# A change to a kernel

A Trainium2 kernel in Tile for eight cores. Each change is traced through the code before it is run; then its result is given, and at the end why.

## The inputs

From the reference program:

~~~python
D_MODEL = 1024
BATCH = 1
SEQ = 2048
DEPTH = 1
CHUNK = 64
HEAD_DIM = 64
N_HEADS_A = 8
N_HEADS_B = 8
D_A = N_HEADS_A * HEAD_DIM
D_B = N_HEADS_B * HEAD_DIM
D_MIX = D_A + D_B
N_LEFT_CHUNKS = 8
BAND_CHUNKS = N_LEFT_CHUNKS + 1
REL_CLIP = 128
Q_BLOCK = 128
D_FF = 2816
CONV_WIDTH = 3
LN_EPS = 1e-5
DEEPNORM_ALPHA = (2.0 * DEPTH) ** 0.25
DEEPNORM_BETA = (8.0 * DEPTH) ** -0.25
PROJ_COLS = 3 * D_A + N_HEADS_A + 3 * D_B
SPLITS = (D_A, 2 * D_A, 3 * D_A, 3 * D_A + N_HEADS_A,
          3 * D_A + N_HEADS_A + D_B, 3 * D_A + N_HEADS_A + 2 * D_B)
kernel_name = "hymba_style_fox_chunkband_convffn_deepnorm"
_drawn_inputs = setup_float32
def setup_float32(seed: int = 0) -> dict:
    key = jax.random.key(0)
    ks = jax.random.split(key, 16)
    f32 = jnp.float32
    x = jax.random.normal(ks[0], (BATCH, SEQ, D_MODEL), f32)
    col_scale = np.ones((PROJ_COLS,), np.float32)
    col_scale[2 * D_A:3 * D_A] = DEEPNORM_BETA
    col_scale[SPLITS[5]:] = DEEPNORM_BETA
    w_in = jax.random.normal(ks[1], (DEPTH, D_MODEL, PROJ_COLS), f32) * (D_MODEL ** -0.5) * jnp.asarray(col_scale)
    b_forget = jax.random.uniform(ks[2], (DEPTH, N_HEADS_A), f32, 2.0, 5.0)
    rel_bias = jax.random.normal(ks[3], (DEPTH, N_HEADS_B, 2 * REL_CLIP + 1), f32) * 0.5
    w_out = jax.random.normal(ks[4], (DEPTH, D_MIX, D_MODEL), f32) * (D_MIX ** -0.5) * DEEPNORM_BETA
    ln1_g = 1.0 + 0.05 * jax.random.normal(ks[5], (DEPTH, D_MODEL), f32)
    ln1_b = 0.02 * jax.random.normal(ks[6], (DEPTH, D_MODEL), f32)
    w_up = jax.random.normal(ks[7], (DEPTH, D_MODEL, 2 * D_FF), f32) * (D_MODEL ** -0.5)
    conv_w = jax.random.normal(ks[8], (DEPTH, CONV_WIDTH, 2 * D_FF), f32) * (CONV_WIDTH ** -0.5)
    conv_b = 0.02 * jax.random.normal(ks[9], (DEPTH, 2 * D_FF), f32)
    w_down = jax.random.normal(ks[10], (DEPTH, D_FF, D_MODEL), f32) * (D_FF ** -0.5) * DEEPNORM_BETA
    ln2_g = 1.0 + 0.05 * jax.random.normal(ks[11], (DEPTH, D_MODEL), f32)
    ln2_b = 0.02 * jax.random.normal(ks[12], (DEPTH, D_MODEL), f32)
    return {"x": x, "w_in": w_in, "b_forget": b_forget, "rel_bias": rel_bias, "w_out": w_out,
            "ln1_g": ln1_g, "ln1_b": ln1_b, "w_up": w_up, "conv_w": conv_w, "conv_b": conv_b,
            "w_down": w_down, "ln2_g": ln2_g, "ln2_b": ln2_b}
def setup_float32(seed=0):
    import zlib
    import numpy as np
    out = dict(_drawn_inputs(seed))
    spreads = {}
    factors = {'rel_bias': 7.119, 'conv_b': 6.395, 'ln2_b': 2.892}
    for name, (base, spread) in spreads.items():
        noise = np.random.default_rng([zlib.crc32(name.encode()), seed]).standard_normal(out[name].shape)
        drawn = base * np.exp(spread * noise) if base else spread * noise
        out[name] = __import__('jax').numpy.asarray(drawn.astype(out[name].dtype))
    for name, factor in factors.items():
        out[name] = (out[name] * factor).astype(out[name].dtype)
    return out
def setup_inputs():
    return {k: jnp.asarray(v).astype(jnp.bfloat16) for k, v in setup_float32(0).items()}
~~~

## The kernel

This version passes the check below.

~~~python
import math
import numpy as np
import concourse.bass as bass
import concourse.tile as tile
from concourse import act_sets, mybir
from concourse.kernels.custom_comms.mesh import tile_mesh_allgather_device
from concourse.replica_groups import get_cc_xor_peer_info
F32 = mybir.dt.float32
BF = mybir.dt.bfloat16
I32 = mybir.dt.int32
AF = mybir.ActivationFunctionType
OP = mybir.AluOpType
ALPHA = 2.0 ** 0.25
EPS = 1e-5
GROUPS = [list(range(8))]
N_PAIR = 22
EARLY = 12
EXP_LN_SET = [s.name for s in act_sets.SETS].index("natural_log_exp_and_others")
AXES = ("core_a", "core_b", "hbm")
def input_shard_spec():
    return {
        "rel_bias": (None, AXES, None),
        "b_forget": (None, AXES),
    }
def kernel(tc, ins, outs):
    nc = tc.nc
    x = ins["x"][0]
    w_in = ins["w_in"][0]
    w_out = ins["w_out"][0]
    w_up = ins["w_up"][0]
    w_down = ins["w_down"][0]
    out = outs[0][0]
    pid = nc.partition_id()
    KB = 1024
    pools = []
    def pool(**kw):
        p = tc.tile_pool(**kw)
        pools.append(p)
        return p.__enter__()
    man = pool(name="man", bufs=1)
    cst = pool(name="cst", bufs=1)
    wk = pool(name="wk", bufs=2)
    sf = pool(name="sf", bufs=1)
    ps = pool(name="ps", bufs=1, space=bass.MemoryType.PSUM)
    xT = man.tile([128, 8, 2064], BF, name="xT", offset=0)
    wd_a = man.tile([128, 16, 1024], BF, name="wd_a", offset=0)
    wd_b = man.tile([128, 6, 1024], BF, name="wd_b", offset=33 * KB)
    base = 45 * KB
    QA = man.tile([128, 2048], BF, name="QA", offset=base)
    KA = man.tile([128, 2048], BF, name="KA", offset=base + 4 * KB)
    QB = man.tile([128, 2048], BF, name="QB", offset=base + 8 * KB)
    KBt = man.tile([128, 2048], BF, name="KBt", offset=base + 12 * KB)
    V = man.tile([128, 16, 130], BF, name="V", offset=base + 16 * KB)
    QAs, KAs, QBs, KBs = ([t[:, i * 512:(i + 1) * 512] for i in range(4)] for t in (QA, KA, QB, KBt))
    Vs = [V[:, 4 * i:4 * i + 4, :] for i in range(4)]
    base_p = base + 20 * KB + 256
    n_p = 4
    PAs = [man.tile([128, 16, 128], BF, name=f"PA{i}", offset=base_p + i * 5376) for i in range(n_p)]
    PBs = [man.tile([128, 5, 128], BF, name=f"PB{i}", offset=base_p + i * 5376 + 4096) for i in range(n_p)]
    def tl(t4, i):
        return t4[i // 4][:, (i % 4) * 128:(i % 4) * 128 + 128]
    n_late = N_PAIR - EARLY
    late_bytes = n_late * 4 * KB
    end_p = max(base_p + n_p * 5376, base + late_bytes)
    wu_late = [
        man.tile([128, 8, 2, 128], BF, name=f"wul{i}", offset=base + i * 4 * KB) for i in range(n_late)
    ]
    off = (end_p + 31) // 32 * 32
    wo = man.tile([128, 8, 1024], BF, name="wo", offset=off)
    every = man.tile([128, 8, 1024], BF, name="every", offset=off)
    off += 16 * KB
    wu_early = man.tile([128, 8, 2, EARLY * 128], BF, name="wue", offset=off)
    off += EARLY * 4 * KB
    wq = man.tile([128, 8, 128], BF, name="wq", offset=off)
    wk_ = man.tile([128, 8, 128], BF, name="wk_", offset=off + 2 * KB)
    wv = man.tile([128, 8, 129], BF, name="wv", offset=off + 4 * KB)
    rT = man.tile([128, 8, 130], F32, name="rT", offset=off)
    r2s = [man.tile([128, 1024], F32, name=f"r2f{b}", offset=off) for b in range(2)]
    off += 6176
    ident = cst.tile([128, 128], BF, name="ident")
    nc.gpsimd.memset(ident[:], 0.0)
    nc.gpsimd.affine_select(ident[:], ident[:], pattern=[[-1, 128]], compare_op=OP.not_equal, fill=1.0,
                            base=0, channel_multiplier=1)
    tri = cst.tile([128, 128], F32, name="tri")
    nc.gpsimd.memset(tri[:], 1.0)
    nc.gpsimd.affine_select(tri[:], tri[:], pattern=[[1, 128]], compare_op=OP.is_ge, fill=0.0,
                            base=0, channel_multiplier=-1)
    onesf = cst.tile([128, 128], F32, name="onesf")
    nc.gpsimd.memset(onesf[:], 1.0)
    ones_m = cst.tile([128, 128], BF, name="ones_m")
    nc.gpsimd.memset(ones_m[:], 1.0 / 1024.0)
    mhalf = cst.tile([128, 1], F32, name="mhalf")
    nc.gpsimd.memset(mhalf[:], -0.5)
    eps_t = cst.tile([128, 1], F32, name="eps_t")
    nc.gpsimd.memset(eps_t[:], EPS / (ALPHA * ALPHA))
    bias_n = sf.tile([128, 2176], BF, name="bias_n")
    nc.vector.memset(bias_n[:, 0:512], 0.0)
    nc.scalar.add_instruction(mybir.InstLoadActFuncSet(
        name=nc.get_next_instruction_name(), act_func_set_id=EXP_LN_SET, engine=mybir.EngineType.Activation))
    def wslice(c0, n, reg_mult):
        return w_in[:, bass.ds(pid * reg_mult + c0, n)].rearrange("(k p) c -> p k c", p=128)
    nc.scalar.dma_start(wq[:, :, 0:64], wslice(0, 64, 64))
    nc.scalar.dma_start(wk_[:, :, 0:64], wslice(512, 64, 64))
    nc.scalar.dma_start(wq[:, :, 64:128], wslice(1544, 64, 64))
    nc.scalar.dma_start(wk_[:, :, 64:128], wslice(2056, 64, 64))
    nc.scalar.dma_start(wv[:, :, 128:129], wslice(1536, 1, 1))
    nc.scalar.dma_start(wv[:, :, 0:64], wslice(1024, 64, 64))
    nc.scalar.dma_start(wv[:, :, 64:128], wslice(2568, 64, 64))
    nc.vector.memset(xT[:, :, 0:16], 0.0)
    for h in range(2):
        for kk in range(8):
            nc.sync.dma_start(xT[:, kk, 16 + h * 1024:16 + (h + 1) * 1024],
                              x[h * 1024:(h + 1) * 1024, kk * 128:(kk + 1) * 128], transpose=True)
    bfg = cst.tile([128, 1], BF, name="bfg")
    nc.gpsimd.dma_start(bfg[:], ins["b_forget"][0:1, 0:1].broadcast_to([128, 1]))
    rb_skew = nc.dram_tensor("rb_skew", [128, 400], BF)
    nc.gpsimd.dma_start(rb_skew[:, 0:257], ins["rel_bias"][0].broadcast_to([128, 257]))
    nc.gpsimd.dma_start(rb_skew[:, 257:384], ins["rel_bias"][0, 0:1, 0:127].broadcast_to([128, 127]))
    c_far = cst.tile([128, 1], BF, name="c_far")
    nc.gpsimd.dma_start(c_far[:], ins["rel_bias"][0, 0:1, 256:257].broadcast_to([128, 1]))
    bt_raw = cst.tile([128, 256], BF, name="bt_raw")
    nc.gpsimd.dma_start(bt_raw[:], bass.AP(rb_skew[:, :].tensor, 128, [[399, 128], [1, 256]]))
    BT = cst.tile([128, 256], F32, name="BT")
    nc.gpsimd.tensor_scalar(BT[:], bt_raw[:], c_far[:], None, OP.subtract)
    nc.gpsimd.affine_select(BT[:], BT[:], pattern=[[-1, 256]], compare_op=OP.is_ge, fill=0.0,
                            base=128, channel_multiplier=1)
    nc.gpsimd.memset(BT[64:128, 0:64], -30000.0)
    cwr = cst.tile([44, 4, 128], BF, name="cwr")
    nc.sync.dma_start(cwr[:, 0:3, :], ins["conv_w"][0].rearrange("j (t c) -> t j c", c=128))
    nc.sync.dma_start(cwr[:, 3, :], ins["conv_b"][0].rearrange("(t c) -> t c", c=128))
    lnr = cst.tile([8, 2, 128], BF, name="lnr")
    nc.sync.dma_start(lnr[:, 0, :], ins["ln1_g"][0].rearrange("(t c) -> t c", c=128))
    nc.sync.dma_start(lnr[:, 1, :], ins["ln1_b"][0].rearrange("(t c) -> t c", c=128))
    msk_np = np.ones((8, 128), np.float32)
    msk_np[0] = 0.0
    msk_t = nc.inline_tensor(msk_np, name="halo_mask")
    hmask = cst.tile([128, 1], F32, name="hmask")
    nc.sync.dma_start(hmask[:], msk_t[bass.ds(pid, 1), :].rearrange("a p -> p a"))
    g2 = cst.tile([128, 1024], BF, name="g2")
    b2 = cst.tile([128, 1024], BF, name="b2")
    big = []
    def load(dst, src):
        i = nc.sync.dma_start(dst, src)
        if len(big) >= 2:
            tc.add_manual_dep(i.ins, big[-2].ins.name,
                              mybir.DependencyInfo(mybir.DependencyClass.Sync, mybir.DependencyReason.DATA),
                              reason="pace")
        big.append(i)
    def load_up(f):
        for vg in range(2):
            c0 = vg * 2816 + f * 128
            src = w_up[:, c0:c0 + (256 if f < EARLY else 128)].rearrange("(k p) c -> p k c", p=128)
            if f < EARLY:
                load(wu_early[:, :, vg, f * 128:f * 128 + (256 if f < EARLY else 128)], src)
            else:
                load(wu_late[f - EARLY][:, :, vg, :], src)
    def load_down(f):
        t = wd_a[:, f:f + 2, :] if f < 16 else wd_b[:, f - 16:f - 14, :]
        load(t, w_down[f * 128:(f + 2) * 128, :].rearrange("(k p) c -> p k c", p=128))
    def load_first():
        for c in range(2):
            for hh in range(2):
                load(wo[hh * 64:(hh + 1) * 64, :, c * 512:(c + 1) * 512],
                     w_out[hh * 512:(hh + 1) * 512, c * 512:(c + 1) * 512].rearrange("(r p) c -> p r c", p=64))
        for f in range(0, 8, 2):
            load_up(f)
    def load_second():
        load(g2[:], ins["ln2_g"][0:1, :].broadcast_to([128, 1024]))
        load(b2[:], ins["ln2_b"][0:1, :].broadcast_to([128, 1024]))
        for f in range(0, 8, 2):
            load_down(f)
        for f in range(8, EARLY, 2):
            load_up(f)
            load_down(f)
        for f in range(12, N_PAIR, 2):
            load_down(f)
    cw = cst.tile([128, 4, 44], F32, name="cw")
    ln1 = cst.tile([128, 2, 8], F32, name="ln1")
    def param_transposes():
        cw_ps = ps.tile([128, 4, 64], BF, tag="o", bufs=2, name="cw_ps")
        for j in range(4):
            nc.tensor.transpose(cw_ps[:, j, 0:44], cwr[:, j, :], ident[0:44, 0:44])
        ln_ps = ps.tile([128, 2, 64], BF, tag="o", bufs=2, name="ln_ps")
        for j in range(2):
            nc.tensor.transpose(ln_ps[:, j, 0:8], lnr[:, j, :], ident[0:8, 0:8])
        nc.vector.tensor_scalar(cw[:, :, 0:22], cw_ps[:, :, 0:22], 1.0 / ALPHA, None, OP.mult)
        nc.vector.tensor_copy(cw[:, :, 22:44], cw_ps[:, :, 22:44])
        nc.vector.tensor_copy(ln1[:], ln_ps[:, :, 0:8])
    for i in range(4):
        nc.gpsimd.memset(Vs[i][:, :, 64:65], 1.0)
        nc.gpsimd.memset(Vs[i][:, :, 129:130], 1.0)
        nc.gpsimd.memset(QBs[i][0:64, :], 0.0)
    Fz = cst.tile([128, 16], F32, name="Fz")
    lf = cst.tile([128, 16], F32, name="lf")
    incl = cst.tile([128, 16], F32, name="incl")
    excl = cst.tile([128, 16], F32, name="excl")
    bff = cst.tile([128, 1], F32, name="bff")
    nc.vector.tensor_copy(bff[:], bfg[:])
    fq = cst.tile([128, 2, 70, 16], BF, name="fq")
    nc.vector.memset(fq[:, 0, :, :], 0.0)
    nc.vector.memset(fq[:, 0, 67:70, :], 1.0)
    nc.vector.memset(fq[:, 1, :, :], 0.0)
    nc.vector.memset(fq[:, 1, 64:67, :], -1.0)
    nident = cst.tile([128, 128], BF, name="nident")
    nc.vector.tensor_scalar(nident[:], ident[:], -1.0, None, OP.mult)
    ones16 = cst.tile([128, 16], F32, name="ones16")
    nc.vector.memset(ones16[:], 1.0)
    def qk_mm(i, kk, dq, dk):
        t0 = 16 + i * 512
        nc.tensor.matmul(dq[:], wq[:, kk, :], xT[:, kk, t0:t0 + 512], start=kk == 0, stop=kk == 7)
        nc.tensor.matmul(dk[:], wk_[:, kk, :], xT[:, kk, t0:t0 + 512], start=kk == 0, stop=kk == 7)
    def v_mm(t, kk, dst, first):
        t0 = 16 + t * 128
        nc.tensor.matmul(dst, xT[:, kk, t0:t0 + 128], wv[:, kk, 0:128], start=(kk == 0 and first), stop=kk == 7,
                         skip_group_check=True)
    def qk_out(i, dq, dk):
        nc.scalar.activation(QAs[i][0:64, :], dq[0:64, :], AF.Copy, scale=0.125)
        nc.vector.tensor_copy(KBs[i][:], dk[:])
        nc.scalar.activation(QBs[i][64:128, :], dq[64:128, :], AF.Copy, scale=0.125)
        nc.scalar.copy(KAs[i][0:64, :], dk[0:64, :])
    def v_out(t0, n, src):
        i, u = divmod(t0, 4)
        nc.vector.tensor_copy(Vs[i][:, u:u + n, :].rearrange("p t (a c) -> p t a c", a=2)[:, :, :, 0:64],
                              src.rearrange("p t (a c) -> p t a c", a=2))
    def f_mm(t, kk, dst):
        t0 = 16 + t * 128
        nc.tensor.matmul(dst[:, t % 8:t % 8 + 1], xT[:, kk, t0:t0 + 128], wv[:, kk, 128:129],
                         start=kk == 0 and t % 8 == 0, stop=kk == 7, skip_group_check=True)
    def proj_first():
        s_q = [ps.tile([128, 512], F32, tag="s", bufs=4, name=f"pq{c}") for c in range(2)]
        s_k = [ps.tile([128, 512], F32, tag="s", bufs=4, name=f"pk{c}") for c in range(2)]
        v_d = [ps.tile([128, 512], F32, tag="d", bufs=2, name=f"pv{c}") for c in range(2)]
        f0 = ps.tile([128, 8], F32, tag="o", bufs=2, name="f0")
        lag = 4
        for kk in range(8):
            for c in range(2):
                qk_mm(c, kk, s_q[c], s_k[c])
            if kk >= lag:
                for t in range(8):
                    f_mm(t, kk - lag, f0)
            if kk >= 6:
                for t in range(4):
                    v_mm(t, kk - 6, v_d[0][:, t * 128:(t + 1) * 128], t == 0)
        for kk in range(8 - lag, 8):
            for t in range(8):
                f_mm(t, kk, f0)
        nc.vector.tensor_scalar(Fz[:, 0:8], f0[:], bff[:], None, OP.add)
        for kk in range(2, 8):
            for t in range(4):
                v_mm(t, kk, v_d[0][:, t * 128:(t + 1) * 128], t == 0)
        for kk in range(4):
            for t in range(4):
                v_mm(4 + t, kk, v_d[1][:, t * 128:(t + 1) * 128], t == 0)
        cum_chain(0, 8)
        qk_out(0, s_q[0], s_k[0])
        v_out(0, 4, v_d[0][:].rearrange("p (t c) -> p t c", c=128))
        for kk in range(4, 8):
            for t in range(4):
                v_mm(4 + t, kk, v_d[1][:, t * 128:(t + 1) * 128], t == 0)
        qk_out(1, s_q[1], s_k[1])
        v_out(4, 4, v_d[1][:].rearrange("p (t c) -> p t c", c=128))
    def proj_quarter(i):
        dq = ps.tile([128, 512], F32, tag="d", bufs=2, name=f"pq{i}")
        dk = ps.tile([128, 512], F32, tag="d", bufs=2, name=f"pk{i}")
        for kk in range(8):
            qk_mm(i, kk, dq, dk)
        qk_out(i, dq, dk)
        for t0, n in ((0, 3), (3, 1)):
            v = ps.tile([128, 512], F32, tag="d", bufs=2, name=f"pv{i}{t0}")
            for t in range(n):
                x0 = 16 + (4 * i + t0 + t) * 128
                for kk in range(8):
                    nc.tensor.matmul(v[:, t * 129:(t + 1) * 129], xT[:, kk, x0:x0 + 128], wv[:, kk, :],
                                     start=kk == 0, stop=kk == 7)
            src = v[:, 0:n * 129].rearrange("p (t c) -> p t c", c=129)
            v_out(4 * i + t0, n, src[:, :, 0:128])
            c = 4 * i + t0
            nc.vector.tensor_scalar(Fz[:, c:c + n], src[:, :, 128], bff[:], None, OP.add)
    def cum_chain(c0, n):
        c = slice(c0, c0 + n)
        ab = wk.tile([128, n], F32, name=f"ab{n}", bufs=1)
        nc.scalar.activation(ab[:], Fz[:, c], AF.Abs)
        ex = wk.tile([128, n], F32, name=f"ex{n}", bufs=1)
        nc.scalar.activation(ex[:], ab[:], AF.Exp, scale=-1.0)
        lg = wk.tile([128, n], F32, name=f"lg{n}", bufs=1)
        nc.scalar.activation(lg[:], ex[:], AF.Ln, bias=1.0)
        nc.vector.scalar_tensor_tensor(lf[:, c], Fz[:, c], 0.0, lg[:], OP.min, OP.subtract)
        nc.vector.tensor_tensor_scan(incl[:, c], ones16[:, c], lf[:, c], incl[:, c0 - 1:c0] if c0 else 0.0, OP.mult, OP.add)
        nc.vector.tensor_tensor(excl[:, c], incl[:, c], lf[:, c], OP.subtract)
        c_ps = ps.tile([128, n], F32, tag="o", bufs=2, name="c_ps")
        nc.tensor.matmul(c_ps[:], tri[:], lf[:, c], start=True, stop=False)
        nc.tensor.matmul(c_ps[:], onesf[:], excl[:, c], start=False, stop=True)
        nc.vector.tensor_copy(fq[:, 0, 64, c], c_ps[:])
        r1 = wk.tile([128, n], F32, name=f"r1{n}", bufs=1)
        nc.vector.tensor_tensor(r1[:], c_ps[:], fq[:, 0, 64, c], OP.subtract)
        nc.vector.tensor_copy(fq[:, 0, 65, c], r1[:])
        nc.vector.tensor_tensor(fq[:, 0, 66, c], r1[:], fq[:, 0, 65, c], OP.subtract)
        nc.vector.tensor_copy(fq[:, 1, 67:70, c], fq[:, 0, 64:67, c])
    def augment(i):
        for a, dst, idn in ((0, QAs[i], ident), (1, KAs[i], nident)):
            aug = ps.tile([128, 512], F32, tag="o", bufs=2, name=f"aug{i}{a}")
            for t in range(4):
                nc.tensor.matmul(aug[0:70, t * 128:(t + 1) * 128], fq[:, a, :, i * 4 + t], idn[:],
                                 start=True, stop=True)
            if a == 0:
                nc.vector.tensor_copy(dst[64:70, :], aug[64:70, :])
            else:
                nc.scalar.copy(dst[64:70, :], aug[64:70, :])
    xres = cst.tile([128, 8, 2, 130], BF, name="xres")
    def take_residual(b):
        nc.gpsimd.tensor_copy(xres[:, :, b, :], xT[:, :, bass.ds(pid * 128 + (b * 1024 + 14), 130)])
    ys = [cst.tile([128, 8, 130], BF, name=f"ys{b}") for b in range(2)]
    yr = [cst.tile([128, 8, 130], BF, name=f"yr{b}") for b in range(2)]
    nc.vector.memset(ys[0][:, 0, 0:2], 0.0)
    recs = [cst.tile([128, 8, 2], F32, name=f"recs{b}") for b in range(2)]
    def attention(qt):
        qa = tl(QAs, qt)
        qb = tl(QBs, qt)
        PA = PAs[qt % n_p]
        PB = PBs[qt % n_p]
        for g in range(0, qt + 1, 4):
            n = min(4, qt + 1 - g)
            s = ps.tile([128, 512], F32, tag="s", bufs=4, name="sA")
            for i in range(n):
                kt = g + i
                nc.tensor.matmul(s[:, i * 128:(i + 1) * 128], tl(KAs, kt)[0:70, :], qa[0:70, :],
                                 start=True, stop=True)
            nc.scalar.activation(PA[:, g:g + n, :].rearrange("p a b -> p (a b)"), s[:, 0:n * 128], AF.Exp)
        nc.gpsimd.affine_select(PA[:, qt, :], PA[:, qt, :], pattern=[[1, 128]], compare_op=OP.is_ge, fill=0.0,
                                base=0, channel_multiplier=-1)
        kts = [qt - i for i in range(5) if qt - i >= 0]
        s = ps.tile([128, 512], F32, tag="s", bufs=4, name="sB")
        near = kts[:2]
        for i, kt in enumerate(near):
            nc.tensor.matmul(s[:, i * 128:(i + 1) * 128], tl(KBs, kt), qb,
                             start=True, stop=True)
        nn = len(near) * 128
        nc.vector.tensor_tensor(s[:, 0:nn], s[:, 0:nn], BT[:, 0:nn], OP.add)
        nc.scalar.activation(PB[:, 0:len(near), :].rearrange("p a b -> p (a b)"), s[:, 0:nn], AF.Exp)
        far = kts[2:]
        if far:
            s2 = ps.tile([128, 512], F32, tag="s", bufs=4, name="sB2")
            for i, kt in enumerate(far):
                nc.tensor.matmul(s2[:, i * 128:(i + 1) * 128], tl(KBs, kt), qb,
                                 start=True, stop=True)
            nc.scalar.activation(PB[:, 2:2 + len(far), :].rearrange("p a b -> p (a b)"), s2[:, 0:len(far) * 128], AF.Exp)
        if len(kts) == 5:
            nc.gpsimd.memset(PB[0:64, 4, 64:128], 0.0)
        o = ps.tile([128, 2, 128], F32, tag="d" if qt >= 12 else "o", bufs=2, name="o")
        for kt in range(qt + 1):
            nc.tensor.matmul(o[:, 0, 0:65], PA[:, kt, :], Vs[kt // 4][:, kt % 4, 0:65], start=kt == 0, stop=kt == qt)
        for i, kt in enumerate(kts):
            nc.tensor.matmul(o[:, 1, 0:65], PB[:, i, :], Vs[kt // 4][:, kt % 4, 65:130], start=i == 0, stop=i == len(kts) - 1)
        b, S = divmod(qt, 8)
        rec = recs[b][:, S, :].unsqueeze(2)
        nc.vector.reciprocal(rec, o[:, :, 64:65])
        y = wk.tile([128, 2, 64], BF, name="y")
        nc.vector.scalar_tensor_tensor(y[:], o[:, :, 0:64], 1.0 / ALPHA, rec.broadcast_to([128, 2, 64]),
                                       OP.mult, OP.mult)
        yt = ps.tile([128, 128], BF, tag="o", bufs=2, name="yt")
        nc.tensor.transpose(yt[:], y[:].rearrange("p a b -> p (a b)"), ident[:])
        nc.vector.tensor_copy(ys[b][:, S, 2:130], yt[:])
        if qt < 15:
            b1, S1 = divmod(qt + 1, 8)
            nc.vector.tensor_copy(ys[b1][:, S1, 0:2], yt[:, 126:128])
    R_LO, R_HI, NEG = 1e-20, 1e20, -1e30
    ENGS = [mybir.EngineType.PE, mybir.EngineType.Activation, mybir.EngineType.DVE, mybir.EngineType.Pool, mybir.EngineType.SP]
    bads = {}
    def count_unsafe(b):
        r = recs[b][:].rearrange("p a b -> p (a b)")
        lo = wk.tile([128, 16], F32, name="lo", bufs=1)
        nc.vector.tensor_scalar(lo[:], r, R_LO, None, OP.is_ge)
        cnt = wk.tile([128, 1], F32, name="cnt", bufs=1)
        nc.vector.scalar_tensor_tensor(lo[:], r, R_HI, lo[:], OP.is_le, OP.mult, accum_out=cnt[:])
        tot = ps.tile([1, 1], F32, tag="o", bufs=2, name="tot")
        nc.tensor.matmul(tot[:], cnt[:], onesf[:, 0:1], start=True, stop=True)
        bads[b] = cst.tile([1, 1], I32, name=f"bad{b}")
        nc.vector.tensor_scalar(bads[b][:], tot[:], -1.0, 2048.0, OP.mult, OP.add)
    def f32_halves(t):
        v = t[:].rearrange("p a b -> p (a b)").bitcast(F32)
        return v[:, 0:512], v[:, 512:1024]
    qa_c = sf.tile([128, 128], BF, name="qa_c")
    qb_c = sf.tile([128, 128], BF, name="qb_c")
    mx = sf.tile([128, 4], F32, name="mx")
    nm = sf.tile([128, 1], F32, name="nm")
    pos = sf.tile([128, 3, 16], F32, name="pos")
    lim = sf.tile([128, 3], F32, name="lim")
    rec_s = sf.tile([128, 2, 1], F32, name="rec_s")
    y_s = sf.tile([128, 2, 64], BF, name="y_s")
    def safe_batch(b):
        s_sb, msk = f32_halves(PAs[2])
        col, rest = f32_halves(PAs[3])
        near, identf = rest[:, 0:256], rest[:, 256:384]
        Pn = PAs[1]
        PT = PAs[0]
        nc.gpsimd.iota(col, pattern=[[1, 512]], base=0, channel_multiplier=0,
                       allow_small_or_imprecise_dtypes=True)
        for j, (cm, base_, extra) in enumerate(((1, 1, 0.0), (0, 64, 64.0), (0, -512, 64.0))):
            nc.gpsimd.iota(pos[:, j, :], pattern=[[128, 16]], base=base_, channel_multiplier=cm,
                           allow_small_or_imprecise_dtypes=True)
            if extra:
                nc.vector.tensor_scalar(pos[64:128, j, :], pos[64:128, j, :], extra, None, OP.add)
        nc.vector.tensor_copy(identf, ident[:])
        nats = []
        for i in range(2):
            t = ps.tile([128, 128], F32, tag="o", bufs=2, name="nat")
            nc.tensor.matmul(t[:], BT[:, i * 128:(i + 1) * 128], identf, start=True, stop=True)
            nats.append(t)
        for i in range(2):
            nc.vector.tensor_copy(near[:, (1 - i) * 128:(2 - i) * 128], nats[i][:])
        with tc.For_i(0, 8, 1) as iv:
            qt = iv + 8 * b
            nc.vector.tensor_copy(qa_c[0:70, :], QA[0:70, bass.ds(qt * 128, 128)])
            nc.vector.tensor_copy(qb_c[:], QB[:, bass.ds(qt * 128, 128)])
            nc.vector.memset(bias_n[:], 0.0)
            nc.vector.tensor_copy(bias_n[:, bass.ds(qt * 128, 256)], near)
            o = ps.tile([128, 2, 128], F32, tag="o", bufs=2, name="o_s")
            for a in range(2):
                def logits(g):
                    ks = slice(g * 512, (g + 1) * 512)
                    s_ = ps.tile([128, 512], F32, tag="s", bufs=4, name="s_n")
                    if a == 0:
                        nc.tensor.matmul(s_[:], qa_c[0:70, :], KA[0:70, ks], start=True, stop=True)
                    else:
                        nc.tensor.matmul(s_[:], qb_c[:], KBt[:, ks], start=True, stop=True)
                    nc.vector.tensor_scalar(lim[:], pos[:, :, bass.ds(qt, 1)].rearrange("p a b -> p (a b)"),
                                            -512.0 * g, None, OP.add)
                    nc.vector.tensor_scalar(msk, col, lim[:, a:a + 1], NEG, OP.is_ge, OP.mult)
                    nc.vector.tensor_tensor(s_sb, s_[:], msk, OP.add)
                    if a == 1:
                        nc.vector.tensor_scalar(msk, col, lim[:, 2:3], NEG, OP.is_lt, OP.mult)
                        nc.vector.tensor_tensor(s_sb, s_sb, msk, OP.add)
                        nc.vector.tensor_tensor(s_sb, s_sb, bias_n[:, 128 + g * 512:640 + g * 512], OP.add)
                for g in range(2 * b + 2):
                    logits(g)
                    nc.vector.tensor_reduce(mx[:, g:g + 1], s_sb, mybir.AxisListType.X, OP.max)
                nc.vector.tensor_reduce(nm[:], mx[:, 0:2 * b + 2], mybir.AxisListType.X, OP.max)
                nc.vector.tensor_scalar(nm[:], nm[:], -1.0, None, OP.mult)
                for g in range(2 * b + 2):
                    logits(g)
                    nc.scalar.activation(Pn[:, 4 * g:4 * g + 4, :].rearrange("p a b -> p (a b)"), s_sb, AF.Exp,
                                         bias=nm[:])
                    tp = ps.tile([128, 4, 128], BF, tag="s", bufs=4, name="tp")
                    for j in range(4):
                        nc.tensor.transpose(tp[:, j, :], Pn[:, 4 * g + j, :], ident[:])
                    nc.vector.tensor_copy(PT[:, 4 * g:4 * g + 4, :], tp[:])
                for kt in range(8 * b + 8):
                    nc.tensor.matmul(o[:, a, 0:65], PT[:, kt, :], V[:, kt, a * 65:a * 65 + 65],
                                     start=kt == 0, stop=kt == 8 * b + 7)
            nc.vector.reciprocal(rec_s[:], o[:, :, 64:65])
            nc.vector.scalar_tensor_tensor(y_s[:], o[:, :, 0:64], 1.0 / ALPHA, rec_s[:].broadcast_to([128, 2, 64]),
                                           OP.mult, OP.mult)
            yt = ps.tile([128, 128], BF, tag="o", bufs=2, name="yt_s")
            nc.tensor.transpose(yt[:], y_s[:].rearrange("p a b -> p (a b)"), ident[:])
            nc.vector.tensor_copy(ys[b][:, bass.ds(iv, 1), 2:130].rearrange("p a b -> p (a b)"), yt[:])
        nc.vector.tensor_copy(ys[b][:, 1:8, 0:2], ys[b][:, 0:7, 128:130])
        if b == 0:
            nc.vector.tensor_copy(ys[1][:, 0, 0:2], ys[0][:, 7, 128:130])
    def guard(b):
        n_bad = nc.values_load(bads[b][:], engines=ENGS, min_val=0, max_val=2048)
        with tc.If(n_bad > 0):
            safe_batch(b)
    def exchange(b):
        with tc.collective(replica_groups=GROUPS, shared_outs=[yr[b][:]], sems=1) as cc:
            (recv,) = cc.sems
            inc = cc.remote_dma_broadcast_einops(yr[b][:], ys[b][:], remote_sem=recv,
                                                 rearrange="R p S f -> S p R f")
            cc.wait_inc(recv, inc, acquire=[yr[b][:]])
    def rsqrt(dst, v, shape):
        sh = wk.tile(shape, I32, name=f"rs_i{shape[1]}", bufs=1)
        nc.vector.tensor_scalar(sh[:], v.bitcast(I32), 1, None, OP.logical_shift_right)
        yi = wk.tile(shape, I32, name=f"rs_y{shape[1]}", bufs=1)
        nc.vector.tensor_scalar(yi[:], sh[:], -1.0, float(0x5F3759DF), OP.mult, OP.add)
        cur = yi[:].bitcast(F32)
        for it in range(2):
            a = wk.tile(shape, F32, name=f"rs_a{shape[1]}", bufs=1)
            nc.vector.tensor_tensor(a[:], cur, cur, OP.mult)
            nc.vector.scalar_tensor_tensor(a[:], a[:], -0.5, v, OP.mult, OP.mult)
            nxt = dst if it == 1 else wk.tile(shape, F32, name=f"rs_n{shape[1]}{it}", bufs=1)[:]
            nc.vector.scalar_tensor_tensor(nxt, a[:], 1.5, cur, OP.add, OP.mult)
            cur = nxt
    EPS_S = EPS / (ALPHA * ALPHA)
    x1T = [cst.tile([128, 8, 130], BF, name=f"x1T{b}") for b in range(2)]
    def outproj_ln(b):
        rbf = wk.tile([128, 8, 130], BF, tag="rbf", name="rbf", bufs=1)
        for g in range(3):
            n = 3 if g < 2 else 2
            op = ps.tile([128, 3, 130], F32, tag="o", bufs=2, name="op")
            for i in range(n):
                m = g * 3 + i
                for R in range(8):
                    nc.tensor.matmul(op[:, i, :], wo[:, R, m * 128:(m + 1) * 128], yr[b][:, R, :],
                                     start=R == 0, stop=False)
                nc.tensor.matmul(op[:, i, :], ident[:], xres[:, m, b, :], start=False, stop=True)
            nc.scalar.copy(rT[:, g * 3:g * 3 + n, :], op[:, 0:n, :])
            nc.vector.tensor_copy(rbf[:, g * 3:g * 3 + n, :], op[:, 0:n, :])
        mean = ps.tile([128, 130], F32, tag="o", bufs=2, name="mean")
        for m in range(8):
            nc.tensor.matmul(mean[:], ones_m[:], rbf[:, m, :], start=m == 0, stop=m == 7)
        sq = wk.tile([128, 8, 130], BF, tag="rbf", name="sq", bufs=1)
        for h in range(2):
            hs = slice(4 * h, 4 * h + 4)
            nc.vector.tensor_tensor(rT[:, hs, :], rT[:, hs, :], mean[:].unsqueeze(1).broadcast_to([128, 4, 130]),
                                    OP.subtract)
            nc.scalar.activation(sq[:, hs, :], rT[:, hs, :], AF.Square)
        var = ps.tile([128, 130], F32, tag="o", bufs=2, name="var")
        for m in range(8):
            nc.tensor.matmul(var[:], ones_m[:], sq[:, m, :], start=m == 0, stop=m == 7)
        rstd = wk.tile([128, 130], F32, name="rstd", bufs=1)
        ve = wk.tile([128, 130], F32, name="ve", bufs=1)
        nc.vector.tensor_scalar(ve[:], var[:], EPS_S, None, OP.add)
        rsqrt(rstd[:], ve[:], [128, 130])
        for h in range(2):
            hs = slice(4 * h, 4 * h + 4)
            nc.vector.tensor_tensor(rT[:, hs, :], rT[:, hs, :], rstd[:].unsqueeze(1).broadcast_to([128, 4, 130]),
                                    OP.mult)
            for m in range(4 * h, 4 * h + 4):
                if m % 2:
                    nc.gpsimd.tensor_scalar(x1T[b][:, m, :], rT[:, m, :], ln1[:, 0, m:m + 1], ln1[:, 1, m:m + 1],
                                            OP.mult, OP.add)
                else:
                    nc.scalar.activation(x1T[b][:, m, :], rT[:, m, :], AF.Identity, scale=ln1[:, 0, m:m + 1],
                                         bias=ln1[:, 1, m:m + 1])
        if b == 0:
            nc.vector.tensor_scalar(x1T[b][:, :, 0:2], x1T[b][:, :, 0:2], hmask[:], None, OP.mult)
    def wup_tile(kk, vg, f):
        if f < EARLY:
            return wu_early[:, kk, vg, f * 128:(f + 1) * 128]
        return wu_late[f - EARLY][:, kk, vg, :]
    def wdn_tile(f, n):
        t = wd_a[:, f, :] if f < 16 else wd_b[:, f - 16, :]
        return t[:, n * 512:(n + 1) * 512]
    def load_late():
        for f in range(EARLY, N_PAIR):
            load_up(f)
    LAG = 3
    def peer(arm, r):
        return get_cc_xor_peer_info(arm.logical + r, r, node_id_4=arm.node_id_4).peer_dma_mask
    def ffn(b):
        acc = []
        hs = {}
        def residual():
            for n in range(2):
                acc.append(ps.tile([128, 512], F32, tag="d", bufs=2, name=f"acc{b}{n}"))
                for m in range(4):
                    nc.tensor.matmul(acc[n][:, m * 128:(m + 1) * 128], x1T[b][:, 4 * n + m, 2:130], ident[:],
                                     start=m == 0, stop=False, skip_group_check=True)
        def up(f):
            u = ps.tile([128, 2, 130], F32, tag="s", bufs=4, name="u")
            for vg in range(2):
                for kk in range(8):
                    nc.tensor.matmul(u[:, vg, :], wup_tile(kk, vg, f), x1T[b][:, kk, :], start=kk == 0, stop=kk == 7)
            t = wk.tile([128, 2, 128], F32, name="cv", bufs=3)
            for vg in range(2):
                ch = vg * 22 + f
                nc.scalar.activation(t[:, vg, :], u[:, vg, 2:130], AF.Identity, scale=cw[:, 2, ch:ch + 1],
                                     bias=cw[:, 3, ch:ch + 1])
                nc.vector.scalar_tensor_tensor(t[:, vg, :], u[:, vg, 1:129], cw[:, 1, ch:ch + 1], t[:, vg, :],
                                               OP.mult, OP.add)
                nc.vector.scalar_tensor_tensor(t[:, vg, :], u[:, vg, 0:128], cw[:, 0, ch:ch + 1], t[:, vg, :],
                                               OP.mult, OP.add)
            ge = wk.tile([128, 128], F32, name="ge", bufs=3)
            nc.scalar.activation(ge[:], t[:, 1, :], AF.Gelu_apprx_tanh)
            h = wk.tile([128, 128], BF, name="h", bufs=6)
            nc.vector.tensor_tensor(h[:], t[:, 0, :], ge[:], OP.mult)
            hs[f] = h
        def down(f):
            for n in range(2):
                nc.tensor.matmul(acc[n][:], hs[f][:], wdn_tile(f, n), start=False, stop=f == N_PAIR - 1,
                                 skip_group_check=True)
        for f in range(N_PAIR):
            if b == 0 and f == 13:
                outproj_ln(1)
            up(f)
            if b == 0 and f == 2:
                guard(1)
                exchange(1)
                load_late()
            if f == LAG:
                residual()
            if f >= LAG:
                down(f - LAG)
        if b == 1:
            dummy = wk.tile([128, 1], F32, name="dummy", bufs=1)
            nc.scalar.activation(dummy[:], hs[N_PAIR - 1][:, 0:1], AF.Sqrt, scale=0.0, bias=eps_t[:])
        for f in range(N_PAIR - LAG, N_PAIR):
            down(f)
        r2 = r2s[b]
        st = wk.tile([128, 2, 6], F32, name="st")
        for n in range(2):
            nc.vector.bn_stats(st[:, n, :], acc[n][:])
        mv = wk.tile([128, 2], F32, name="mv")
        nc.vector.bn_aggr(mv[:], st[:].rearrange("p a b -> p (a b)"))
        rstd = wk.tile([128, 1], F32, name="rstd2")
        ot = wk.tile([128, 1024], BF, name="ot", bufs=1)
        if b == 0:
            nc.vector.tensor_scalar(rstd[:], mv[:, 1:2], EPS_S, None, OP.add)
            nc.gpsimd.tensor_tensor(rstd[:], rstd[:], mhalf[:], OP.pow)
            nb = wk.tile([128, 1], F32, name="nb")
            nc.vector.scalar_tensor_tensor(nb[:], mv[:, 0:1], -1.0, rstd[:], OP.mult, OP.mult)
            for n in range(2):
                ns = slice(n * 512, (n + 1) * 512)
                nc.scalar.activation(r2[:, ns], acc[n][:], AF.Identity, scale=rstd[:], bias=nb[:])
            nc.gpsimd.tensor_tensor(r2[:], r2[:], g2[:], OP.mult)
            nc.gpsimd.tensor_tensor(ot[:], r2[:], b2[:], OP.add)
        else:
            nc.scalar.activation(rstd[:], mv[:, 1:2], AF.Sqrt, bias=eps_t[:])
            nc.vector.reciprocal(rstd[:], rstd[:])
            for n in range(2):
                ns = slice(n * 512, (n + 1) * 512)
                nc.vector.scalar_tensor_tensor(r2[:, ns], acc[n][:], mv[:, 0:1], g2[:, ns], OP.subtract, OP.mult)
                nc.vector.scalar_tensor_tensor(ot[:, ns], r2[:, ns], rstd[:], b2[:, ns], OP.mult, OP.add)
        rows = out[b * 1024:(b + 1) * 1024, :].rearrange("(r p) f -> p r f", p=128)
        if b == 0:
            tile_mesh_allgather_device(tc, every[:], ot[:], "R p f -> S p R f", replica_groups=GROUPS)
            nc.sync.dma_start(rows, every[:])
            return
        halves = [slice(0, 512), slice(512, 1024)]
        with tc.collective(replica_groups=GROUPS, shared_outs=[every[:]], sems=2) as cc:
            for arm in tc.SwitchCoreId([mybir.EngineType.Pool]):
                rank = arm.logical % 8
                if rank == 0:
                    cc.wait_entry_barrier(synchronizes=[])
                    total = sum(peer(arm, r).bit_count() for r in range(1, 8))
                    for n in range(2):
                        cc.wait_inc(cc.sems[n], total, acquire=[every[:, 1:8, halves[n]]])
                    continue
                to = get_cc_xor_peer_info(arm.logical, rank, node_id_4=arm.node_id_4)
                for n in range(2):
                    cc.remote_dma(every[:, rank, halves[n]], ot[:, halves[n]], remote_sem=cc.sems[n],
                                  pid=to.peer_pid, routing_id=to.peer_routing_id, dma_engine_mask=to.peer_dma_mask)
        for n in range(2):
            nc.scalar.dma_start(rows[:, 0, halves[n]], ot[:, halves[n]])
            nc.sync.dma_start(rows[:, 1:8, halves[n]], every[:, 1:8, halves[n]])
    with tc.manual_schedule(engines={mybir.EngineType.PE}):
        warm = ps.tile([128, 512], F32, tag="o", bufs=2, name="warm")
        for _ in range(16):
            nc.tensor.matmul(warm[:], ones_m[:], bias_n[:, 0:512], start=True, stop=True)
        proj_first()
    load_first()
    take_residual(0)
    augment(0)
    augment(1)
    for qt in range(8):
        attention(qt)
    count_unsafe(0)
    proj_quarter(2)
    guard(0)
    exchange(0)
    cum_chain(8, 4)
    augment(2)
    take_residual(1)
    load_second()
    param_transposes()
    attention(8)
    attention(9)
    proj_quarter(3)
    cum_chain(12, 4)
    augment(3)
    attention(10)
    attention(11)
    attention(12)
    outproj_ln(0)
    for qt in range(13, 16):
        attention(qt)
    count_unsafe(1)
    ffn(0)
    ffn(1)
    for p in reversed(pools):
        p.__exit__(None, None, None)
~~~

## The check

Each version is built for the chip and then run in the instruction-level simulator with its race detector on. The run must end, and the outputs must be finite and agree with the reference within bounds. A version can fail by a data race, a semaphore race, a deadlock, NaN or inf, wrong values, a read of memory that it has not written, or a refusal by the build. The simulator fills memory that was never written with NaN and refuses most reads of bytes that still belong to an earlier tile. Tile gives a tile its slot at its first write; tiles of one tag take their slots in the order in which the code first writes them, while other ready work may be reordered; a deadlock over slots is found when the kernel is built.

## Change 1, to the kernel above

~~~diff
--- before.py
+++ after.py
@@ -393,6 +393,8 @@
         near, identf = rest[:, 0:256], rest[:, 256:384]
         Pn = PAs[1]
         PT = PAs[0]
+        if b == 1:
+            nc.gpsimd.tensor_copy(cw[:, 3, :], cw[:, 3, :])
         nc.gpsimd.iota(col, pattern=[[1, 512]], base=0, channel_multiplier=0,
                        allow_small_or_imprecise_dtypes=True)
         for j, (cm, base_, extra) in enumerate(((1, 1, 0.0), (0, 64, 64.0), (0, -512, 64.0))):
@@ -418,7 +420,7 @@
             for a in range(2):
                 def logits(g):
                     ks = slice(g * 512, (g + 1) * 512)
-                    s_ = ps.tile([128, 512], F32, tag="s", bufs=4, name="s_n")
+                    s_ = ps.tile([128, 512], F32, tag="d", bufs=2, name="s_n")
                     if a == 0:
                         nc.tensor.matmul(s_[:], qa_c[0:70, :], KA[0:70, ks], start=True, stop=True)
                     else:
@@ -440,7 +442,7 @@
                     logits(g)
                     nc.scalar.activation(Pn[:, 4 * g:4 * g + 4, :].rearrange("p a b -> p (a b)"), s_sb, AF.Exp,
                                          bias=nm[:])
-                    tp = ps.tile([128, 4, 128], BF, tag="s", bufs=4, name="tp")
+                    tp = ps.tile([128, 4, 128], BF, tag="d", bufs=2, name="tp")
                     for j in range(4):
                         nc.tensor.transpose(tp[:, j, :], Pn[:, 4 * g + j, :], ident[:])
                     nc.vector.tensor_copy(PT[:, 4 * g:4 * g + 4, :], tp[:])
@@ -539,6 +541,7 @@
     def ffn(b):
         acc = []
         hs = {}
+        us = {}
         def residual():
             for n in range(2):
                 acc.append(ps.tile([128, 512], F32, tag="d", bufs=2, name=f"acc{b}{n}"))
@@ -550,6 +553,9 @@
             for vg in range(2):
                 for kk in range(8):
                     nc.tensor.matmul(u[:, vg, :], wup_tile(kk, vg, f), x1T[b][:, kk, :], start=kk == 0, stop=kk == 7)
+            us[f] = u
+        def gate(f):
+            u = us.pop(f)
             t = wk.tile([128, 2, 128], F32, name="cv", bufs=3)
             for vg in range(2):
                 ch = vg * 22 + f
@@ -572,10 +578,15 @@
             if b == 0 and f == 13:
                 outproj_ln(1)
             up(f)
+            if b == 0 and f < 2:
+                continue
             if b == 0 and f == 2:
                 guard(1)
                 exchange(1)
                 load_late()
+                gate(0)
+                gate(1)
+            gate(f)
             if f == LAG:
                 residual()
             if f >= LAG:
~~~

### Trace

1. The diff, hunk by hunk.
 - `safe_batch`: for b == 1 only, a Pool copy of `cw[:, 3, :]` onto itself, [128, 44] F32 in SBUF.
 - `logits`: `s_n` moves from PSUM tag "s" (4 slots) to tag "d" (2 slots).
 - `safe_batch`, second pass: `tp` moves in the same way.
 - `ffn`: a new dict `us`.
 - `up(f)` now ends after the 16 matmuls, with `us[f] = u`. The conv, gelu and product become `gate(f)`, which starts with `u = us.pop(f)`.
 - Loop: for b == 0 and f < 2, `continue` follows `up(f)`. At f == 2, `guard(1)`, `exchange(1)`, `load_late()`, `gate(0)`, `gate(1)` run, then `gate(f)`. Every other trip runs `gate(f)` right after `up(f)`.

2. Names and order in `ffn(0)`.
 - Trip 0: `up(0)`, us = {0}, continue. Trip 1: `up(1)`, us = {0,1}, continue.
 - Trip 2: `up(2)`, guard, exchange, late loads, gates 0, 1, 2; us is empty.
 - Trip 3: `up(3)`, `gate(3)`, `residual()`, `down(0)` with `hs[0]` already set.
 - Trip 13: `outproj_ln(1)`, `up(13)`, `gate(13)`, `down(10)`. Trip 21: `up(21)`, `gate(21)`, `down(18)`; the tail does 19, 20, 21.
 - The `continue` skips only tests for f == 2, f == 13 and f >= 3, none true at f = 0 or 1.
 - In `ffn(1)` the condition `b == 0` is false, so every trip pops its own key, and `hs[N_PAIR - 1]` exists before `dummy`. No key is missing and no pair is gated twice.

3. Can tag "s" run out? Its tiles are pq/pk, sA/sB/sB2 and u; each attention tile is released after its Exp.
 - Before the guard u0, u1, u2 hold three of four slots, as their readers now lie behind the guard.
 - With the old tags, `s_n` and `tp` would have shared the single free slot. Now the If body takes none from "s".
 - `up(3)` takes the fourth slot. `up(4)` needs u0 released, which comes with the last of the `scalar_tensor_tensor` reads in `gate(0)`; these need the conv weights, u0 and a `cv` buffer. None of those depends on `up(4)`. No cycle in "s".

4. Can tag "d" run out or be held across the guard?
 - At `guard(0)`, the earlier "d" tiles are those of `proj_quarter(2)`: pq2, pk2 read by `qk_out(2)`, and pv20, pv23 read by `v_out` and the `Fz` add. All readers come before the guard, and the next user is `proj_quarter(3)`.
 - At `guard(1)`, the earlier ones are the `o` tiles of attentions 12 to 15, whose last readers are the reciprocal and the scaling into `y`.
 - The long-lived "d" tiles are the two `acc` tiles. `residual()` makes them at f == 3, one trip after the guard. Could their matmuls, ready early through `x1T[0]` and `ident`, be moved ahead of the guard and pin both slots? Tiles of one tag are first written in code order, and the body's `s_n` and `tp` come first in the code. That order closes the question.

5. Are two "d" slots enough inside `For_i`?
 - With b = 1 each a does four `logits` calls for the maxima, then four of s_n, tp.
 - s_n(0) is slot 0, read by `tensor_tensor(s_sb, s_[:], msk, OP.add)` and released. s_n(1) is slot 1, s_n(2) slot 0 again.
 - In the second pass s_n(g) is dead before the Exp reads `s_sb`; tp(g) is released by the copy to `PT`, which needs nothing later. At most two are wanted for progress.
 - `o_s` stays in "o" with `yt_s`, as before: two slots. The two `nat` tiles are copied before the loop.
 - Last trip, iv = 7, qt = 15: the same sequence, closed by the back-edge barrier.

6. Bytes and banks. 4 + 2 + 2 = 8 banks, unchanged. `s_n` is 512 × 4 = 2048 bytes, one bank; `tp` is 4 × 128 × 2 = 1024 bytes in one bank.
 The Trainium skill's PSUM page has a bf16 transpose clear the bank's has_written bits; here each transpose has a bank that no accumulation shares while `tp` lives, so no open group loses bits.
 A later acc0 or acc1 begins with `start=m == 0`, so leftover bits in a reused "d" bank do not matter.

7. Does u survive the longer wait? u is [128, 2, 130] F32, 1040 bytes. The vg = 1 start clears bits only, not the finished vg = 0 data. The bank belongs to u until the gate's last read, and body matmuls go to "d" and "o" banks, so no body matmul touches u's bank.

8. The new Pool copy. SBUF to SBUF, F32, 128 partitions: legal for GpSimd, which must stay off PSUM.
 - `cw` is written by `param_transposes()` for all 4 × 44 columns, well before `guard(1)`: columns 0:22 of each row by the multiply, 22:44 by the copy. Nothing unwritten is read.
 - Source and destination coincide element for element, so the values stay, taken branch or not.
 - Its Pool neighbour is the `iota` into `col`, in the `PAs[3]` bytes, disjoint from `cw`.
 - Readers of row 3 are the bias operands in `gate`, all after the guard now. The recorded write-to-read edge puts their activation after the If, and the two vector steps follow through `t`. That keeps the Gelu work from being hoisted ahead of the block.
 Could an untaken branch leave a wait unmet? Tile generates the waits, and an If is one scheduled unit; the body already writes `ys[1]`, read outside by `exchange(1)`, in the same fashion.

9. ScalarE tables. The body's Exp now precedes all Gelu; formerly it followed two or three. The skill's activation page says a compiler pass places a load before each activation that needs one, placed per block, so both the Exp in the body and the Gelu after it get their set. Fewer switches, not fewer loads than needed.

10. SBUF reuse. `load_late()` still follows `guard(1)`, so overwriting QA, KA, V and the PAs by `wu_late` keeps its order against the body's reads. `up(0..2)` read only `wu_early`, since EARLY is 12. `cv` and `ge` have 3 buffers, each used up inside its gate. `h` has 6: at trip 3 h0 to h3 live, then one freed per `down`; the steady count is 4.

11. Collective. `exchange(1)` comes before the gates in code. The gates need nothing from `yr[1]`; ys[1] comes from attention or the body. No core's send in `exchange(1)` depends on a gate, and receive semaphores are untouched.

12. Weighing. Arithmetic and operands of every gate are unchanged; only their place moves. The riskiest new access is the body's use of tag "d", which would block if `acc` were written first; `if f == LAG: residual()`, after the guard in code order, closes it. Second is u0 to u2 held across the guard, closed by three of four slots and no "s" tile in the body. The forecast is a pass.

Verdict before the run: it passes the check (chance of passing: 88 in 100).

### Result

The version passed the check.

## Why change 1 passed

A near version deadlocked:

~~~text
concourse.bass_interp.DeadlockException: Deadlock detected!
Tile wul0_132 (needed by I-2068, InstDMACopy from kernel.py::143) is waiting for a slot of tag 'offset=46080 bytes=4096 bufs=1 align_bytes=32' of pool 'man' (bufs=1); all of that tag's slots are held by QA_119.
Tile s_n_1854 (needed by I-1822, BassTileConditionalBlock from kernel.py::463) is waiting for a slot of tag 's' of pool 'ps' (bufs=4); only 3 of that tag's slots are held (by u_1757, u_1774, u_1791), but this control-flow block can't start until as many are free as its body uses.
If the tiles on a line above must be live at the same time, raise bufs= for their tag or give some of them another tag.
[cut]
~~~

From that version to this one:

~~~diff
--- before.py
+++ after.py
@@ -421,5 +421,5 @@
                 def logits(g):
                     ks = slice(g * 512, (g + 1) * 512)
-                    s_ = ps.tile([128, 512], F32, tag="s", bufs=4, name="s_n")
+                    s_ = ps.tile([128, 512], F32, tag="d", bufs=2, name="s_n")
                     if a == 0:
                         nc.tensor.matmul(s_[:], qa_c[0:70, :], KA[0:70, ks], start=True, stop=True)
@@ -443,5 +443,5 @@
                     nc.scalar.activation(Pn[:, 4 * g:4 * g + 4, :].rearrange("p a b -> p (a b)"), s_sb, AF.Exp,
                                          bias=nm[:])
-                    tp = ps.tile([128, 4, 128], BF, tag="s", bufs=4, name="tp")
+                    tp = ps.tile([128, 4, 128], BF, tag="d", bufs=2, name="tp")
                     for j in range(4):
                         nc.tensor.transpose(tp[:, j, :], Pn[:, 4 * g + j, :], ident[:])
~~~

The place most likely to break is the runtime block of `guard(1)`. `gate(0)` to `gate(2)` now follow it in the code. The added Pool copy of `cw[:, 3, :]` inside the block makes their activations wait for it, since they take that row as bias. So u0, u1 and u2 keep three of the four "s" slots until the block has run.

The near version still gave `s_n` and `tp` the tag "s". Its message states the deciding rule: the block cannot start until as many slots are free as its body uses. Only one was free. The gates waited for the block and the block waited for the slots that the gates release. The `wul0` line, waiting for QA's bytes, is likely a consequence, because the block reads `QA`.

Here `tag="d", bufs=2` on both tiles takes the body off "s". Both "d" slots can come free first: the `o` tiles of attentions 12 to 15 have readers that need nothing from the block. `residual()`, which first writes the two `acc` tiles, comes at `f == LAG`, after the guard in code order, and first writes within a tag follow that order. The body's "o" tiles stay within two slots, and u0 to u2 hold none of those.

On a chip. No chip run of this version is shown, and a pass in the simulator leaves that open.

The trace in hindsight. Steps 3 and 4 together decided it: u0 to u2 hold three "s" slots, and `acc` comes after the body in "d". Step 3 is false in one place: "would have shared the single free slot". With the old tags the block never starts on one free slot, because it needs as many free as its body uses, and the message shows that deadlock. Step 5 counts slots "wanted for progress", but the test is at the block's start. Its two "d" slots still hold, as both can be free then. Step 2 misstates the `continue`: the `f == 13` test stands before it and is not skipped, while `gate(f)` is skipped, which is harmless because `gate(0)` and `gate(1)` run at f == 2. The result settles the doubts over `acc` being written early and over the body's "d" use at build time.

To carry over. When tiles stay live across a `tc.If` whose body they must wait for, count, for each tag of which the body uses no tile from outside, the slots free at the block's start against all that the tiles first written in its body use (at most the tag's `bufs`), not against what its steps need one at a time.
